# A change to a kernel

A Trainium2 kernel in raw Bass. Each change is traced through the code before it is run; then its result is given, and at the end why.

## The inputs

From the reference program:

~~~python
D_MODEL = 1024
BATCH = 1
SEQ = 256
DEPTH = 2
ROPE_THETA = 500000.0
NORM_EPS = 1e-6
LN_EPS = 1e-5
Q_BLOCK = 128
N_EVEN = (DEPTH + 1) // 2
N_ODD = DEPTH // 2
A_WIDTH = D_MODEL // 2
A_QK_DIM = 64
A_HEADS = A_WIDTH // (2 * A_QK_DIM)
A_V_DIM = 2 * A_QK_DIM
A_ROT = A_QK_DIM // 4
B_WIDTH = D_MODEL // 2
B_GROUPS = 4
B_GROUP_CH = B_WIDTH // B_GROUPS
B_CHUNK = 128
EVEN_IN = 3 * A_WIDTH + 2 * B_WIDTH
C_WIDTH = D_MODEL // 2
C_WINDOWS = (2, 4, 8, 16)
C_GROUPS = len(C_WINDOWS)
C_GROUP_CH = C_WIDTH // C_GROUPS
D_HEADS = 8
D_NOPE = 64
D_ROPE = 32
D_V = 64
D_Q_RANK = 384
D_KV_RANK = 256
D_WIDTH = D_HEADS * D_V
ODD_IN = C_WIDTH + D_Q_RANK + D_KV_RANK + D_ROPE
FFN_DENSE = 2816
N_EXPERTS = 8
TOP_K = 2
FFN_EXPERT = 3584
kernel_name = "hybrid_diffattn_sgu_pool_mla_moe"
~~~

The reference program's inputs, by name, type and shape:

~~~text
x: float32 [1, 256, 1024]
norm_mix_even: float32 [1, 1024]
w_in_even: float32 [1, 1024, 2560]
lam_q1: float32 [1, 64]
lam_k1: float32 [1, 64]
lam_q2: float32 [1, 64]
lam_k2: float32 [1, 64]
subln_g: float32 [1, 128]
sgu_ln_g: float32 [1, 512]
sgu_ln_b: float32 [1, 512]
sgu_w: float32 [1, 4, 128, 128]
sgu_b: float32 [1, 4, 128]
w_out_even: float32 [1, 1024, 1024]
norm_ffn_even: float32 [1, 1024]
ffn_wg: float32 [1, 1024, 2816]
ffn_wu: float32 [1, 1024, 2816]
ffn_wd: float32 [1, 2816, 1024]
norm_mix_odd: float32 [1, 1024]
w_in_odd: float32 [1, 1024, 1184]
pool_w: float32 [1, 4, 128, 128]
pool_scale: float32 [1, 512]
q_norm_g: float32 [1, 384]
w_uq: float32 [1, 384, 768]
kv_norm_g: float32 [1, 256]
w_ukv: float32 [1, 256, 1024]
w_out_odd: float32 [1, 1024, 1024]
norm_ffn_odd: float32 [1, 1024]
router: float32 [1, 1024, 8]
moe_wg: float32 [1, 8, 1024, 3584]
moe_wu: float32 [1, 8, 1024, 3584]
moe_wd: float32 [1, 8, 3584, 1024]
final_norm: float32 [1024]
~~~

## The kernel

This version passes the check below. Parts that the changes do not touch are left out, as marked.

~~~python
import math
from contextlib import ExitStack
import numpy as np
import concourse.bass as bass
from concourse import mybir
F32 = mybir.dt.float32
F32R = mybir.dt.float32r
I32 = mybir.dt.int32
ALU = mybir.AluOpType
ACT = mybir.ActivationFunctionType
AX = mybir.AxisListType
P = 128
D = 1024
S = 256
T = S // P
# ... lines 16 to 18 left out
MAPS = 8
# ... lines 20 to 25 left out
NE, FE = 8, 3584
FB = FE // 512
SLOTS = P
EXTRA = 2 * S // (SLOTS + 1)
ITEMS = NE + EXTRA
NEG = -1e30
CQ, CKV = 384, 256
WINDOWS = (2, 4, 8, 16)
CONST = {}
# ... lines 35 to 40 left out
def constants():
# ... lines 42 to 48 left out
    lower8 = (np.arange(NE)[None, :] < np.arange(NE)[:, None]).astype(np.float32).reshape(-1)
    parts = dict(ident=np.eye(P), causal=np.where(i[None, :] <= i[:, None], 0.0, NEG),
                 iota=np.tile(i, (P, 1)), before=(i[:, None] < i[None, :]), ones=np.ones((P, P)),
                 ropeA=rope(2 * A_HALF), ropeD=rope(2 * D_HALF),
                 lower8=np.tile(lower8, (P, 1)), iota8=np.tile(np.arange(NE), (P, 1)))
# ... lines 54 to 64 left out
        self.src, self.shape, self.quantum = src, shape, quantum
# ... lines 66 to 70 left out
def trunk(nc, A, consts_d, bands_d, out):
    units, groups = [], {}
    def add(name, src, shape, quantum):
# ... lines 74 to 76 left out
    def add_out(name, w):
        rows = w[512 * (name == "oe"):512 * (name == "oe") + 512, :].rearrange("(c p) n -> p c n", p=P)
        parts = 1 if name == "oe" else 2
# ... lines 80 to 90 left out
    def add_down(f):
        w = widths[f]
        rows = A["ffn_wd"][0][512 * f:512 * f + w, :].rearrange("(c p) n -> p c n", p=P)
# ... lines 94 to 146 left out
    with ExitStack() as ctx:
        def sbuf(name, shape, dt=F32, on=ctx):
            return on.enter_context(nc.sbuf_tensor(name, [P] + list(shape), dt))
        def sem(name):
            return ctx.enter_context(nc.semaphore(name))
# ... lines 152 to 157 left out
        slot_of = sbuf("slot_of", [T, ITEMS + 1])
        gate_of = sbuf("gate_of", [T, ITEMS])
        active = ctx.enter_context(nc.sbuf_tensor("active", [1, ITEMS + 1], I32))
        expert = ctx.enter_context(nc.sbuf_tensor("expert", [1, ITEMS], I32))
        xn = sbuf("xn", [T, D])
# ... lines 163 to 173 left out
        row_f = sbuf("row_f", [T, 2])
        row_of = ctx.enter_context(nc.sbuf_tensor("row_of", [P, T, 2], I32))
        gate_kept = sbuf("gate_kept", [T, 2])
# ... lines 177 to 208 left out
        pool_s = sbuf("pool_s", [4], on=odd)
        c_hi = sbuf("c_hi", [5, S], F32R, on=odd)
        c_lo = sbuf("c_lo", [5, S], F32R, on=odd)
# ... lines 212 to 230 stand in the diff
        hT_hi = sbuf("hT_hi", [2, 4, P], F32R)
        hT_lo = sbuf("hT_lo", [2, 4, P], F32R)
        y_lo = sbuf("y_lo", [D], F32R)
        pick = sbuf("pick", [T, SLOTS])
        pickT = sbuf("pickT", [S], F32R)
        ring_b = sbuf("ring_b", [RING2 - RING1, 4096])
# ... lines 237 to 242 stand in the diff
        pooledT = qf[:, :, :, :].rearrange("p t m d -> p (t m d)")[:, 0:4 * S].rearrange("p (g s) -> p g s", g=4)
        qf_junk = qf[:, :, :, :].rearrange("p t m d -> p t (m d)")
        ps = ctx.enter_context(nc.psum_tensor("ps", [P, 8, 512], F32))
        flat = ps[:, :, :].rearrange("p b n -> p (b n)")
        xs = nc.dram_tensor("xs", (ITEMS + 1, P, D), F32, kind="Internal").ap()
        def st(name, k=0, n=None):
            at, w = dict(SSQ=(0, 8), MS=(8, 8), ROOT=(16, 8), NEGMAX=(24, 8), ESUM=(32, 8), MAX=(40, 8), EINV=(48, 8),
                         SUM=(56, 2), NEGMU=(58, 2), VSQ=(60, 2), LDOT=(62, 2), LEXP=(64, 2), NLAM=(66, 1), TMP=(67, 1),
                         JUNK=(68, 1), MARK=(69, 1), LEFT=(70, 1), NEGMAX1=(72, 8), ESUM1=(80, 8),
                         EINV1=(88, 8), RSTD=(96, 2), LNBIAS=(98, 2), RSTDQK=(100, 4),
                         SUBC=(104, 1), TABLE=(105, 1))[name]
            return stats[:, at + k:at + k + (w if n is None else n)]
        def con(name):
            a, b = CONST[name]
            return table[:, a:b]
        ident = con("ident")
        def slot(s):
            return ring_a[:, s] if s < RING1 else ring_b[:, s - RING1]
        ident_in, const_in, x_in, lead_gain_in, grow_in, gain_in, even_in, bands_in, odd_in, rw_in = map(sem, (
            "ident_in", "const_in", "x_in", "lead_gain_in", "grow_in", "gain_in", "even_in", "bands_in", "odd_in", "rw_in"))
        loaded = [sem(f"loaded{s}") for s in range(RING2)]
        first_in = [sem(f"first_in{k}") for k in range(units[0].quanta - 1)]
        hi_done, lo_done, q_used = sem("hi_done"), sem("lo_done"), sem("q_used")
        t_ready = [sem("t_ready0"), sem("t_ready1")]
        t_free = [sem("t_free0"), sem("t_free1")]
        t_head, evacuated, kv_first = map(sem, ("t_head", "evacuated", "kv_first"))
        lead_gain_turned, lead_gain_done, gains_turned, gains_done = map(sem, (
            "lead_gain_turned", "lead_gain_done", "gains_turned", "gains_done"))
        ssq_done, ms_done, root_done, rstd_done = map(sem, ("ssq_done", "ms_done", "root_done", "rstd_done"))
        dve_chain = sem("dve_chain")
        lam_dot, lam_exp, roped = sem("lam_dot"), sem("lam_exp"), sem("roped")
        mu_done, vsq_done, ln_ready, ln_step, ln_applied = map(sem, (
            "mu_done", "vsq_done", "ln_ready", "ln_step", "ln_applied"))
        sgu_masked, ob_done, oa_done, od_done = map(sem, ("sgu_masked", "ob_done", "oa_done", "od_done"))
        scored, sc_read, negmax, exped, combined, o_ready = map(sem, (
            "scored", "sc_read", "negmax", "exped", "combined", "o_ready"))
        diag_done, row_done, fgate = sem("diag_done"), sem("row_done"), sem("fgate")
        fsilu, fmul, f_head, f_done, down_added = map(sem, ("fsilu", "fmul", "f_head", "f_done", "down_added"))
        kpe_done = sem("kpe_done")
        h_done = sem("h_done")
        logits_done, top_done, top_exp, sel_done, routed = map(sem, (
# ... lines 284 to 289 stand in the diff
        picked, gathered, pickT_ready, pickT_done, xg_head, xg_rest = map(sem, (
            "picked", "gathered", "pickT_ready", "pickT_done", "xg_head", "xg_rest"))
        silu_done, mul_done, hT_ready, hT_head, hT_rest = map(sem, (
            "silu_done", "mul_done", "hT_ready", "hT_head", "hT_rest"))
        y_head, y_rest, scattered, added, last_added = map(sem, (
            "y_head", "y_rest", "scattered", "added", "last_added"))
        y_half, scale_ready, out_ready, out_ready1, stored = map(sem, (
# ... lines 297 to 306 left out
        def _(sp):
# ... lines 308 to 311 left out
            per = lead.shape[0] // lead.quanta
            for k in range(lead.quanta):
                sp.dma_start(slot(0)[:, k * lead.quantum:(k + 1) * lead.quantum].rearrange("p (c n) -> p c n", c=per),
                             lead.src[:, per * k:per * (k + 1)]).then_inc(
                                 first_in[k] if k < lead.quanta - 1 else loaded[0], 16)
            sp.dma_start(table[:, P:CONSTS], consts_d[:, P:CONSTS]).then_inc(const_in, 16)
            for u, unit in enumerate(units):
# ... lines 319 to 323 left out
                sp.dma_start(slot(u % RING1)[:, 0:unit.size].rearrange("p (c n) -> p c n", c=unit.shape[0]),
                             unit.src).then_inc(loaded[u % RING1], 16)
# ... lines 326 to 344 left out
            def load_tokens(n):
                sp.wait_ge(xs_in, 16 * 2 * T)
                sp.wait_ge(gathered, 2 * n)
                sp.dma_start(xg_rows[:, :], xs[n]).then_inc(xg_loaded, 16)
            def keep_rows(n):
                sp.wait_ge(y_out, 2 * n + 3)
                sp.dma_start(xs[n], y_kept).then_inc(y_stored, 16)
# ... lines 352 to 366 left out
            sp.wait_ge(routed, 1)
# ... lines 368 to 374 left out
            for t in range(T):
                sp.wait_ge((out_ready, out_ready1)[t], 1)
                sp.dma_start(out[0].rearrange("(t p) d -> p t d", p=P)[:, t], xn[:, t, :]).then_inc(stored, 16)
            sp.wait_ge(stored, 16 * T)
        @block.gpsimd
        def _(pool):
# ... lines 381 to 394 left out
            pool.affine_select(out=sgu_w[:, :, :], in_=sgu_w[:, :, :], compare_op=ALU.is_ge, fill=0.0, base=0,
# ... lines 396 to 398 left out
            for t in range(T):
                vg = proj[:, t, 2048:2560]
                pool.tensor_scalar(vg, vg, st("ROOT", t, 1), st("LNBIAS", t, 1), ALU.mult, ALU.add).then_inc(ln_step, 1)
# ... lines 402 to 404 left out
                pool.tensor_tensor(vg, vg, gain[:, 512:1024], ALU.add).then_inc(ln_applied, 1)
# ... lines 406 to 410 left out
            pool.dma_start(pool_w[:, :, :], A["pool_w"][0].rearrange("g c d -> c g d")).then_inc(odd_in, 16)
            with nc.allow_non_contiguous_dma("512 words, once"):
                pool.dma_start(pool_s[:, :], A["pool_scale"][0].rearrange("(g d) -> d g", d=P)).then_inc(odd_in, 16)
# ... lines 414 to 421 stand in the diff
                for n in range(2):
                    pool.indirect_dma_start(xs.rearrange("n p d -> (n p) d"),
                                            bass.IndirectOffsetOnAxis(row_of[:, t, n:n + 1], 0), tokens[:, t, :],
                                            None).then_inc(xs_in, 16)
            pool.wait_ge(xs_in, 16 * 2 * T)
            pool.wait_ge(gathered, 2)
            pool.wait_ge(y_stored, 16 * (NE - 1) + 1)
            for n in range(2):
                if n:
                    pool.wait_ge(kept_added, T)
                for t in range(T):
                    pool.indirect_dma_start(tokens[:, t, :], None, xs.rearrange("n p d -> (n p) d"),
                                            bass.IndirectOffsetOnAxis(row_of[:, t, n:n + 1], 0)).then_inc(kept_in, 16)
        @block.scalar
        def _(act):
            split = [0]
            heads_made = [0]
            copy = nc.scalar.activation
# ... lines 440 to 444 left out
            def hi_upto(n):
                while split[0] < min(n, Q1):
# ... lines 447 to 455 left out
                    copy(w_hi[:, q % NQ, 0:w], slot(u % RING1)[:, k * w:(k + 1) * w], ACT.Copy).then_inc(hi_done, 1)
                    split[0] += 1
            def norm_sums(srcs, junk):
                for c, src in enumerate(srcs):
                    copy(junk[c], src, ACT.Square, accum_out=st("SSQ", c, 1)).then_inc(ssq_done, 1)
# ... lines 461 to 465 left out
            def root(n, w, at=0):
                act.wait_ge(ms_done, n)
                copy(st("ROOT", at, w), st("MS", at, w), ACT.Sqrt).then_inc(root_done, 1)
            def head(name, f, dst, chunks=2, base=0, g=None, each=None):
                k = fills[name] + f
                act.wait_ge(*filled(k))
                src = ps[:, fbank(k), 0:256 * chunks].rearrange("p (c s) -> p c s", c=chunks)
# ... lines 473 to 485 left out
            def evac(k, dst, src):
                act.wait_ge(*filled(k))
                copy(dst, src, ACT.Copy).then_inc(t_free[k % 2], 1)
# ... lines 489 to 492 left out
            def exponentials(L, ee, qt, maps):
                act.wait_ge(negmax, 2 * L + qt + 1)
                mine, neg, total = ((e_first, "NEGMAX", "ESUM"), (ee, "NEGMAX1", "ESUM1"))[qt]
# ... lines 496 to 540 left out
            copy(st("LEXP"), st("LDOT"), ACT.Exp).then_inc(lam_exp, 1)
# ... lines 542 to 588 left out
            for f, w in enumerate(widths):
# ... lines 590 to 594 left out
                copy(x, x, ACT.Silu).then_inc(fsilu, 1)
# ... lines 596 to 599 left out
                copy(f_hi[:, f % 2, 0:c, :], x, ACT.Copy).then_inc(f_head, 1)
# ... lines 601 to 644 left out
            for t in range(T):
                act.wait_ge(*((kv_first, 1) if t == 0 else (q_used, end("ukv"))))
                src = flat[:, 2048 * (1 - t):2048 * (1 - t) + 1024].rearrange("p (m d) -> p m d", m=MAPS)
# ... lines 648 to 662 left out
            for t in range(T):
                ins = copy(proj2[:, t, 0:512], ps[:, 2 + t, :], ACT.Copy, scale=st("RSTD", t, 1))
# ... lines 665 to 670 left out
            for f in range(4):
# ... lines 672 to 675 left out
                copy(xt_hi[:, f, :], ps[:, 6 + k % 2, 0:256], ACT.Copy, scale=pool_s[:, f:f + 1]).then_inc(t_head, 1)
# ... lines 677 to 682 left out
                evac(k, eT2[:, f // 2, 4 * (f % 2):4 * (f % 2) + 4, :],
                     ps[:, 6 + k % 2, :].rearrange("p (m s) -> p m s", m=4))
            hi_upto(b + 7)
            head_tile("od", 0)
# ... lines 687 to 692 stand in the diff
            evac(fills["router"], xT[:, 0:2, :], ps[:, 6 + fills["router"] % 2, :].rearrange("p (c s) -> p c s", c=2))
            act.wait_ge(h_done, 4)
            half_sums(1, (0,))
            k = fills["router"] + 2
# ... lines 697 to 700 left out
            copy(wts[:, :, 1:2], wts[:, :, 0:1], ACT.Exp).then_inc(top_exp, 1)
            assert split[0] == Q1
            def expert_head(i, q):
                j, k = q // 4, q % 4
                if k == 0:
                    fills_before = U1 // RING1 if j % RING2 < RING1 else 0
                    act.wait_ge(loaded[j % RING2], 16 * (fills_before + UI // RING2 * i + j // RING2 + 1))
                act.wait_ge(q_used, Q1 + QI * i + q - NQ + 1)
# ... lines 709 to 718 stand in the diff
                    act.wait_ge(q_used, Q1 + QI * (i + 1))
                nc.scalar.activation(y_kept[:, 512 * half:512 * half + 512], ps[:, 4 + half, :],
                                     ACT.Copy).then_inc(y_out, 1)
            def y_heads(i):
                for half in range(2):
# ... lines 724 to 727 left out
                    nc.scalar.activation(y_hi[:, 512 * half:512 * half + 512], ps[:, 4 + half, :],
                                         ACT.Copy).then_inc(y_head, 1)
            def item_heads(i, start, by_product):
# ... lines 731 to 737 left out
                def hT_heads(f):
                    act.wait_ge(hT_ready, FB * i + f + 1)
                    nc.scalar.activation(hT_hi[:, f % 2], ps[:, 7, :].rearrange("p (c s) -> p c s", c=4),
                                         ACT.Copy).then_inc(hT_head, 1)
                for f in range(FB):
                    if f:
                        heads_ahead(("gate", f))
# ... lines 745 to 750 left out
                    if by_product and f == 3:
                        act.wait_ge(pickT_ready, i - NE + 2)
                        nc.scalar.activation(pickT[:, :], ps[:, 6, 0:S], ACT.Copy).then_inc(pickT_done, 1)
# ... lines 754 to 756 left out
                if not by_product:
                    gathered_heads(i + 1)
                if not by_product:
                    heads_upto(QI + NQ)
                    y_rows(i, 0)
                    heads_upto(QI + NQ + 1)
                    y_rows(i, 1)
# ... lines 764 to 772 stand in the diff
                item_heads(i, AHEAD, False)
            item_heads(NE - 1, AHEAD, True)
            act.wait_ge(routed, 1)
            extra_count = act.value_load(active[0:1, 0:1], min_val=0, max_val=EXTRA)
            with act.Fori(NE, ITEMS) as i:
                with act.If(extra_count + NE - i > 0):
                    y_heads(i - 1)
                    gathered_heads(i)
                    item_heads(i, 0, True)
            copy(st("TABLE"), ident[:, 0:1], ACT.Sqrt)
# ... lines 783 to 789 left out
            copy(xn[:, 1, :], xn[:, 1, :], ACT.Copy, scale=st("ROOT", 1, 1)).then_inc(out_ready1, 1)
        @block.vector
        def _(dve):
# ... lines 793 to 795 left out
            def link(ins):
                chain[0] += 1
                ins.then_inc(dve_chain, 1)
                dve.wait_ge(dve_chain, chain[0])
            def lo_upto(n):
                while split[0] < min(n, Q1):
# ... lines 802 to 805 left out
                    v.tensor_tensor(w_lo[:, q % NQ, 0:w], slot(u % RING1)[:, k * w:(k + 1) * w],
                                    w_hi[:, q % NQ, 0:w].bitcast(F32), ALU.subtract).then_inc(lo_done, 1)
# ... lines 808 to 811 left out
            def mean_eps(w, width, eps=NORM_EPS, src="SSQ"):
                v.tensor_scalar(st("MS", 0, w), st(src, 0, w), 1.0 / width, eps, ALU.mult, ALU.add).then_inc(ms_done, 1)
# ... lines 814 to 826 left out
            def rest(name, f, dst, chunks=2, base=0, g=None, each=None):
# ... lines 828 to 830 left out
                src = ps[:, fbank(k), 0:256 * chunks].rearrange("p (c s) -> p c s", c=chunks)
# ... lines 832 to 843 left out
            def rest_tile(name, t, each=None):
# ... lines 845 to 847 left out
                src = ps[:, 6 + k % 2, :].rearrange("p (c s) -> p c s", c=4)
# ... lines 849 to 855 left out
            def rope(x, tab, half, G, tmp):
                a, _ = CONST[tab]
# ... lines 858 to 870 left out
            def evac(k, dst, src):
                dve.wait_ge(*filled(k))
                v.tensor_copy(dst, src).then_inc(t_free[k % 2], 1)
# ... lines 874 to 878 left out
            def scores0(L, scale, bank):
                dve.wait_ge(scored, 3 * L + 1)
                v.scalar_tensor_tensor(out=e_first, in0=ps[:, bank:bank + 2, :].rearrange("p b (m k) -> p (b m) k", k=P),
                                       scalar=scale, in1=causal, op0=ALU.mult, op1=ALU.add).then_inc(sc_read, 1)
# ... lines 883 to 885 left out
            def scores1(L, ee, scale, bank, half):
# ... lines 887 to 890 left out
                v.scalar_tensor_tensor(out=mine[:, :, P:S], in0=sc[:, :, P:S], scalar=scale, in1=causal[:, 0:4, :],
                                       op0=ALU.mult, op1=ALU.add).then_inc(sc_read, 1)
# ... lines 893 to 897 left out
            def combine(ee, qt):
                dve.wait_ge(exped, qt + 1)
                inv, total = (("EINV", "ESUM"), ("EINV1", "ESUM1"))[qt]
# ... lines 901 to 910 left out
            def residual(half, done, banks, scale=False):
                dve.wait_ge(q_used, done)
                for t in range(T):
                    hb = h[:, t, 512 * half:512 * half + 512]
                    src = ps[:, banks[t] + half * (banks[2]), :]
# ... lines 916 to 1033 left out
            row = rrow[:, :].rearrange("p (u s) -> p u s", u=1)
            for f, w in enumerate(widths):
# ... lines 1036 to 1050 left out
                v.tensor_tensor(f_lo[:, f % 2, 0:c, :], x, f_hi[:, f % 2, 0:c, :].bitcast(F32),
                                ALU.subtract).then_inc(f_done, 1)
# ... lines 1053 to 1071 left out
            v.tensor_scalar(st("MS", 2, 2), st("SSQ", 2, 2), 1.0 / CKV, NORM_EPS, ALU.mult, ALU.add).then_inc(ms_done, 1)
# ... lines 1073 to 1076 left out
            v.tensor_copy(kf[:, :, :, D_NOPE:D_QK], kpe.to_broadcast([P, T, MAPS, 2 * D_HALF])).then_inc(kpe_done, 1)
# ... lines 1078 to 1101 left out
            for f in range(4):
# ... lines 1103 to 1105 left out
                v.scalar_tensor_tensor(out=xt_lo[:, f, :], in0=ps[:, 6 + k % 2, 0:256], scalar=pool_s[:, f:f + 1],
                                       in1=xt_hi[:, f, :].bitcast(F32), op0=ALU.mult,
                                       op1=ALU.subtract).then_inc(t_free[k % 2], 1)
# ... lines 1109 to 1130 left out
            v.tensor_tensor(rwg[:, :, :], rw[:, :, :], gcol[:, GCOLS["norm_ffn_odd"]:GCOLS["norm_ffn_odd"] + KC].rearrange(
                "p (c u) -> p c u", u=1).to_broadcast([P, KC, NE]), ALU.mult).then_inc(rwg_done, 1)
# ... lines 1133 to 1154 left out
            lower = con("lower8").rearrange("p (a b) -> p a b", a=NE)
            for t in range(T):
                mine = lg[:, t, :].rearrange("p (a u) -> p a u", u=1).to_broadcast([P, NE, NE])
                other = lg[:, t, :].rearrange("p (u b) -> p u b", u=1).to_broadcast([P, NE, NE])
                v.tensor_tensor(cmp1[:, t], other, mine, ALU.is_gt)
                ins = v.tensor_tensor(cmp2[:, t], other, mine, ALU.is_equal)
            link(ins)
            both = con("lower8").rearrange("p (u c) -> p u c", u=1).to_broadcast([P, T, NE * NE])
            flat1, flat2 = (c[:, :, :, :].rearrange("p t a b -> p t (a b)") for c in (cmp1, cmp2))
            link(v.tensor_tensor(flat2, flat2, both, ALU.mult))
            link(v.tensor_tensor(flat1, flat1, flat2, ALU.add))
            link(v.reduce_sum(rank[:, :, :], cmp1[:, :, :, :], AX.X))
            v.tensor_scalar(sel[:, :, :], rank[:, :, :], 2.0, None, ALU.is_lt).then_inc(sel_done, 1)
# ... lines 1168 to 1172 left out
            v.memset(slot_of[:, :, ITEMS:ITEMS + 1], -1.0)
            link(v.memset(expert[0:1, 0:NE], 0))
            k = fills["prefix"]
            dve.wait_ge(*filled(k))
            v.tensor_copy(over[:, 2, :], ps[:, 6 + k % 2, 16:24])
            link(v.tensor_scalar(place[:, :, :], ps[:, 6 + k % 2, 0:T * NE].rearrange("p (t n) -> p t n", t=T), 1.0, None,
# ... lines 1179 to 1245 stand in the diff
                v.tensor_tensor(w_lo[:, (Q1 + q) % NQ, 0:1024], slot(j % RING2)[:, 1024 * k:1024 * k + 1024],
                                w_hi[:, (Q1 + q) % NQ, 0:1024].bitcast(F32), ALU.subtract).then_inc(lo_done, 1)
            def choose(n):
# ... lines 1249 to 1259 stand in the diff
                    dve.wait_ge(kept_added, T)
                v.scalar_tensor_tensor(out=h[:, t, :], in0=tokens[:, t, :], scalar=gate_kept[:, t, n:n + 1], in1=h[:, t, :],
                                       op0=ALU.mult, op1=ALU.add).then_inc(kept_added, 1)
            def y_rests(n, half):
                dve.wait_ge(y_head, 2 * n + half + 1)
                v.tensor_tensor(y_lo[:, 512 * half:512 * half + 512], ps[:, 4 + half, :],
                                y_hi[:, 512 * half:512 * half + 512].bitcast(F32),
                                ALU.subtract).then_inc(y_rest, 1)
            def add_rows(i, n, signal, half):
                cols = slice(512 * half, 512 * half + 512)
                dve.wait_ge(scattered, 2 * n + half + 1)
                for t in range(T):
                    v.scalar_tensor_tensor(out=h[:, t, cols], in0=ps[:, 2 * (t + 1) + half, :],
                                           scalar=gate_of[:, t, bass.ds(i, 1)], in1=h[:, t, cols],
                                           op0=ALU.mult, op1=ALU.add).then_inc(signal, 1)
            def with_gain(half, after):
                cols = slice(512 * half, 512 * half + 512)
                dve.wait_ge(last_added, after)
                v.tensor_tensor(xn[:, 1, cols], h[:, 1, cols], gain[:, cols], ALU.mult).then_inc(scale_ready, 1)
            def item_rests(i, start, by_product, kept=False):
# ... lines 1280 to 1286 left out
                def hT_rests(f):
                    dve.wait_ge(hT_head, FB * i + f + 1)
                    v.tensor_tensor(hT_lo[:, f % 2], ps[:, 7, :].rearrange("p (c s) -> p c s", c=4),
                                    hT_hi[:, f % 2].bitcast(F32), ALU.subtract).then_inc(hT_rest, 1)
                for f in range(FB):
                    if f:
                        rests_ahead(("gate", f))
# ... lines 1294 to 1301 left out
                    if kept and f >= 3:
# ... lines 1303 to 1305 left out
                if not by_product:
                    rests_upto(QI)
                    gathered_rests(i + 1)
                    rests_upto(QI + AHEAD)
                else:
                    rests_upto(QI)
# ... lines 1312 to 1327 stand in the diff
            extra_count = dve.value_load(active[0:1, 0:1], min_val=0, max_val=EXTRA)
            with dve.Fori(NE, ITEMS) as i:
                with dve.If(extra_count + NE - i > 0):
# ... lines 1331 to 1333 left out
                    gathered_rests(i)
                    item_rests(i, 0, True)
            dve.wait_ge(gain_in, 16 * 4)
            dve.wait_ge(y_stored, 16 * (NE - 1) + 1)
# ... lines 1338 to 1345 left out
            link(v.tensor_tensor(st("SSQ", 0, 2), st("SSQ", 0, 2), st("SSQ", 2, 2), ALU.add))
# ... lines 1347 to 1349 left out
            v.scalar_tensor_tensor(out=xn[:, 0, :], in0=h[:, 0, :], scalar=st("ROOT", 0, 1),
                                   in1=gain[:, :], op0=ALU.mult, op1=ALU.mult).then_inc(out_ready, 1)
        @block.tensor
        def _(pe):
# ... lines 1354 to 1367 left out
            def keep_pace(n, bank, w):
                for _ in range(n):
                    pe.matmul(ps[:, bank, 0:w], ident, table[:, 0:w], start=True, stop=True)
# ... lines 1371 to 1438 left out
            pe.transpose(ps[:, 5, 0:KC], grow[0:KC, :], ident[0:KC, 0:KC]).then_inc(lead_gain_turned, 1)
# ... lines 1440 to 1447 left out
            for kq in range(4):
# ... lines 1449 to 1452 left out
                if kq == 0:
                    pe.wait_ge(grow_in, 16 * 6)
                    pe.transpose(ps[:, 4, 0:NG], grow[0:NG, :], ident[0:NG, 0:NG]).then_inc(gains_turned, 1)
# ... lines 1456 to 1561 left out
            def ffn_up(f, name):
                w, part, base = widths[f], int(name == "up"), 4 if f == 1 else 0
# ... lines 1564 to 1773 left out
            for f in range(2, 4):
                turn("router", f, h_chunk)
            keep_pace(2, 5, 256)
# ... lines 1777 to 1783 stand in the diff
            o = ps[:, 6 + k % 2, :]
            pe.matmul(o[:, 0:NE], before, sel[:, 0, :], start=True, stop=True)
            pe.matmul(o[:, NE:2 * NE], before, sel[:, 1, :], start=True, stop=False)
# ... lines 1787 to 1793 stand in the diff
                    pe.wait_ge(xg_loaded, 16 * n)
                else:
                    pe.wait_ge(picked, 1)
                for c in range(KC):
                    o = ps[:, c // 4, P * (c % 4):P * (c % 4 + 1)]
                    if moved:
                        ins = pe.transpose(o, xg_rows[:, P * c:P * (c + 1)], ident)
# ... lines 1801 to 1804 left out
                    if c % 4 == 3:
                        ins.then_inc(gathered, 1)
            def gate_up(i, part, quanta_of, first, f):
                for kq in quanta_of:
                    q = 4 * first + kq
                    if f == 0 and part == 0 and kq in (0, 2):
                        pe.wait_ge(xg_rest, 2 * i + 1 + kq // 2)
                    pe.wait_ge(lo_done, Q1 + QI * i + q + 1)
                    for c in range(2):
                        kc = 2 * kq + c
                        ins = three(ps[:, 2 * (f % 2) + part, :], xg_hi[:, kc, :], xg_lo[:, kc, :], (Q1 + q) % NQ,
                                    512 * c, 512 * c + 512, kc == 0, kc == KC - 1)
                    ins.then_inc(q_used, 1)
            def item(i, by_product):
# ... lines 1819 to 1834 left out
                for f in range(FB):
# ... lines 1836 to 1847 left out
                    if f == 2 and by_product:
                        pe.wait_ge(picked, i - NE + 3)
# ... lines 1850 to 1888 left out
            pe.wait_ge(routed, 1)
# ... lines 1890 to 1912 left out
~~~

## The check

Each version is built for the chip and then run in the instruction-level simulator with its race detector on. The run must end, and the outputs must be finite and agree with the reference within bounds. A version can fail by a data race, a semaphore race, a deadlock, NaN or inf, wrong values, a read of memory that it has not written, or a refusal by the build. The simulator fills memory that was never written with NaN and refuses most reads of bytes that still belong to an earlier tile.

## Change 1, to the kernel above

~~~diff
--- before.py
+++ after.py
@@ -212,19 +212,6 @@
         odd.close()
         route = ExitStack()
         xT = sbuf("xT", [KC, S], on=route)
-        lg = sbuf("lg", [T, NE], on=route)
-        top = sbuf("top", [T, 8], on=route)
-        cmp1 = sbuf("cmp1", [T, NE, NE], on=route)
-        cmp2 = sbuf("cmp2", [T, NE, NE], on=route)
-        rank = sbuf("rank", [T, NE], on=route)
-        sel = sbuf("sel", [T, NE], on=route)
-        gate = sbuf("gate", [T, NE], on=route)
-        gtmp = sbuf("gtmp", [T, NE], on=route)
-        place = sbuf("place", [T, NE], on=route)
-        over = sbuf("over", [4, NE], on=route)
-        wts = sbuf("wts", [T, 4], on=route)
-        rows = sbuf("rows", [T, ITEMS], on=route)
-        valid = sbuf("valid", [T, ITEMS], on=route)
         route.close()
         xg_hi = sbuf("xg_hi", [KC, P], F32R)
         xg_lo = sbuf("xg_lo", [KC, P], F32R)
@@ -237,6 +224,18 @@
         g_act = xn[:, 0, 0:512]
         g_mul = xn[:, 0, 512:1024]
         y_kept = xn[:, 1, :]
+        taken = [0]
+        def small(*shape):
+            a = taken[0]
+            taken[0] += math.prod(shape)
+            flat_part = xn[:, 1, a:taken[0]]
+            if len(shape) == 2:
+                return flat_part.rearrange("p (a b) -> p a b", a=shape[0])
+            return flat_part.rearrange("p (a b c) -> p a b c", a=shape[0], b=shape[1])
+        lg, top, rank, sel, gate, gtmp, place = (small(T, NE) for _ in range(7))
+        cmp1, cmp2 = small(T, NE, NE), small(T, NE, NE)
+        over, wts = small(4, NE), small(T, 4)
+        rows, valid, more = small(T, ITEMS), small(T, ITEMS), small(T, 1)
         e_first = xn[:, 0, :].rearrange("p (m k) -> p m k", m=MAPS)
         kf = xn[:, :, 0:768].rearrange("p t (m d) -> p t m d", m=MAPS)
         bands = eT2[:, :, :, :].rearrange("p t m q -> p (t m q)")[:, 0:4 * 384].rearrange("p (g s) -> p g s", g=4)
@@ -284,6 +283,7 @@
             "logits_done", "top_done", "top_exp", "sel_done", "routed"))
         rwg_done = sem("rwg_done")
         xn_done = sem("xn_done")
+        weighted, pool_chain = sem("weighted"), sem("pool_chain")
         zeroed, xs_cleared, rows_done, xs_in, xg_loaded = map(sem, (
             "zeroed", "xs_cleared", "rows_done", "xs_in", "xg_loaded"))
         y_out, y_stored, kept_in, kept_added = map(sem, ("y_out", "y_stored", "kept_in", "kept_added"))
@@ -414,8 +414,88 @@
             pool.wait_ge(zeroed, 1)
             pool.dma_start(xs.rearrange("n p d -> p n d"), zeros[:, :].rearrange("p (u d) -> p u d", u=1).to_broadcast(
                 [P, ITEMS + 1, D])).then_inc(xs_cleared, 16)
+            g = nc.gpsimd
+            settled = [0]
+            def settle(ins):
+                settled[0] += 1
+                ins.then_inc(pool_chain, 1)
+                pool.wait_ge(pool_chain, settled[0])
+            def total(dst, parts, op=ALU.add):
+                settle(g.tensor_tensor(dst, parts[0], parts[1], op))
+                for part in parts[2:]:
+                    settle(g.tensor_tensor(dst, dst, part, op))
+            lower = con("lower8").rearrange("p (a b) -> p a b", a=NE)
+            def gates():
+                pool.wait_ge(weighted, 1)
+                for n in range(2):
+                    settle(g.tensor_scalar(gtmp[:, :, :], rank[:, :, :], float(n), None, ALU.is_equal))
+                    dst = gate if n == 0 else gtmp
+                    settle(g.tensor_tensor(dst[:, :, :], gtmp[:, :, :], wts[:, :, 2 + n:3 + n].to_broadcast([P, T, NE]), ALU.mult))
+                settle(g.tensor_tensor(gate[:, :, :], gate[:, :, :], gtmp[:, :, :], ALU.add))
+                g.tensor_copy(gate_of[:, :, 0:NE], gate[:, :, :])
+            def extras():
+                settle(g.tensor_scalar(over[:, 0, :], over[:, 2, :], float(SLOTS), None, ALU.is_gt))
+                o_row = over[:, 0, :].rearrange("p (u b) -> p u b", u=1)
+                settle(g.tensor_tensor(cmp1[:, 0], o_row.to_broadcast([P, NE, NE]), lower, ALU.mult))
+                total(over[:, 1, :], [cmp1[:, 0, :, b] for b in range(NE)])
+                g.tensor_scalar(place[:, :, :], slot_of[:, :, 0:NE], -float(SLOTS), None, ALU.add)
+                one = cmp2[:, 0, 0:EXTRA, :]
+                nth = con("iota8")[:, 0:EXTRA].rearrange("p (x u) -> p x u", u=1).to_broadcast([P, EXTRA, NE])
+                settle(g.tensor_tensor(one, over[:, 1, :].rearrange("p (u b) -> p u b", u=1).to_broadcast([P, EXTRA, NE]),
+                                     nth, ALU.subtract))
+                settle(g.tensor_scalar(one, one, 0.0, None, ALU.is_equal))
+                settle(g.tensor_tensor(one, one, o_row.to_broadcast([P, EXTRA, NE]), ALU.mult))
+                total(over[:, 3, 0:EXTRA], [cmp2[:, 0, 0:EXTRA, b] for b in range(NE)])
+                which = con("iota8").rearrange("p (u b) -> p u b", u=1).to_broadcast([P, EXTRA, NE])
+                settle(g.tensor_tensor(cmp2[:, 1, 0:EXTRA, :], one, which, ALU.mult))
+                total(over[0:1, 0, 0:1], [over[0:1, 3, x:x + 1] for x in range(EXTRA)])
+                total(over[:, 2, 0:EXTRA], [cmp2[:, 1, 0:EXTRA, b] for b in range(NE)])
+                g.tensor_copy(active[0:1, 0:1], over[0:1, 0, 0:1])
+                g.tensor_copy(expert[0:1, NE:ITEMS], over[0:1, 2, 0:EXTRA])
+                for src, dst in ((place, slot_of), (gate, gate_of)):
+                    for t in range(T):
+                        row = src[:, t, :].rearrange("p (u b) -> p u b", u=1).to_broadcast([P, EXTRA, NE])
+                        ins = g.tensor_tensor(cmp1[:, t, 0:EXTRA, :], row, one, ALU.mult)
+                    settle(ins)
+                    total(dst[:, :, NE:ITEMS], [cmp1[:, :, 0:EXTRA, b] for b in range(NE)])
+                g.memset(st("JUNK"), 0.0).then_inc(routed, 1)
+            def token_rows():
+                slots = slot_of[:, :, 0:ITEMS]
+                g.tensor_scalar(valid[:, :, :], slots, 0.0, None, ALU.is_ge)
+                settle(g.tensor_scalar(rows[:, :, :], slots, float(SLOTS), None, ALU.is_lt))
+                settle(g.tensor_tensor(valid[:, :, :], valid[:, :, :], rows[:, :, :], ALU.mult))
+                nth = con("iota")[:, 0:ITEMS].rearrange("p (u n) -> p u n", u=1).to_broadcast([P, T, ITEMS])
+                settle(g.tensor_scalar(rows[:, :, :], nth, float(SLOTS), 1.0, ALU.mult, ALU.add))
+                settle(g.tensor_tensor(rows[:, :, :], rows[:, :, :], slots, ALU.add))
+                used = over[:, 3, 0:EXTRA].rearrange("p (u n) -> p u n", u=1).to_broadcast([P, T, EXTRA])
+                settle(g.tensor_tensor(valid[:, :, NE:ITEMS], valid[:, :, NE:ITEMS], used, ALU.mult))
+                settle(g.tensor_tensor(rows[:, :, :], rows[:, :, :], valid[:, :, :], ALU.mult))
+                places = [rows[:, :, n:n + 1] for n in range(ITEMS)]
+                total(row_f[:, :, 0:1], places)
+                most = row_f[:, :, 1:2]
+                settle(g.tensor_scalar(most, places[0], 0.0, None, ALU.add))
+                for part in places[1:]:
+                    settle(g.tensor_tensor(more, part, most, ALU.subtract))
+                    settle(g.tensor_scalar(more, more, 0.0, None, ALU.max))
+                    settle(g.tensor_tensor(most, most, more, ALU.add))
+                settle(g.tensor_tensor(row_f[:, :, 0:1], row_f[:, :, 0:1], row_f[:, :, 1:2], ALU.subtract))
+                g.tensor_scalar(row_of[:, :, :], row_f[:, :, :], -1.0, None, ALU.add).then_inc(rows_done, 1)
+            def kept_gates():
+                kept = NE - 1
+                for n in range(2):
+                    settle(g.tensor_tensor(valid[:, :, 0:kept], rows[:, :, 0:kept], row_f[:, :, n:n + 1].to_broadcast(
+                        [P, T, kept]), ALU.subtract))
+                    settle(g.tensor_scalar(valid[:, :, 0:kept], valid[:, :, 0:kept], 0.0, None, ALU.is_equal))
+                    settle(g.tensor_tensor(valid[:, :, 0:kept], valid[:, :, 0:kept], gate_of[:, :, 0:kept], ALU.mult))
+                    total(gate_kept[:, :, n:n + 1], [valid[:, :, m:m + 1] for m in range(kept)])
             pool.wait_ge(xn_done, T)
             gains((A["final_norm"], D))
+            pool.wait_ge(picked, 1)
+            gates()
+            extras()
+            token_rows()
+            kept_gates()
+            g.memset(st("LEFT"), 0.0).then_inc(y_stored, 1)
             pool.wait_ge(xs_cleared, 16)
             pool.wait_ge(rows_done, 1)
             for t in range(T):
@@ -687,6 +767,7 @@
             hi_upto(b + 8)
             head_tile("od", 1)
             hi_upto(end("oo_att", 0) + 3)
+            copy(st("TABLE"), ident[:, 0:1], ACT.Sqrt)
             act.wait_ge(h_done, 3)
             half_sums(0)
             hi_upto(Q1)
@@ -709,10 +790,13 @@
                 nc.scalar.activation(w_hi[:, (Q1 + q) % NQ, 0:1024], slot(j % RING2)[:, 1024 * k:1024 * k + 1024],
                                      ACT.Copy).then_inc(hi_done, 1)
             def gathered_heads(n):
-                for b in range(2):
-                    act.wait_ge(gathered, 2 * n + b + 1)
-                    nc.scalar.activation(xg_hi[:, 4 * b:4 * b + 4, :], ps[:, b, :].rearrange("p (c s) -> p c s", s=P),
-                                         ACT.Copy).then_inc(xg_head, 1)
+                act.wait_ge(gathered, 2 * (n + 1))
+                nc.scalar.activation(xg_hi[:, :, :], ps[:, 0:2, :].rearrange("p b (c s) -> p (b c) s", s=P),
+                                     ACT.Copy).then_inc(xg_head, 2)
+            def first_heads(b):
+                act.wait_ge(gathered, b + 1)
+                nc.scalar.activation(xg_hi[:, 4 * b:4 * b + 4, :], ps[:, b, :].rearrange("p (c s) -> p c s", s=P),
+                                     ACT.Copy).then_inc(xg_head, 1)
             def y_rows(i, half):
                 if half == 0:
                     act.wait_ge(y_stored, 16 * i + 1)
@@ -764,9 +848,9 @@
                     heads_upto(QI + AHEAD)
             for q in range(NQ - 1):
                 expert_head(0, q)
-            gathered_heads(0)
+            for b in range(2):
+                first_heads(b)
             copy(st("MARK"), ident[:, 0:1], ACT.Copy).then_inc(y_out, 1)
-            copy(st("LEFT"), ident[:, 0:1], ACT.Copy).then_inc(y_stored, 1)
             for q in range(NQ - 1, AHEAD):
                 expert_head(0, q)
             with act.Fori(0, NE - 1) as i:
@@ -1179,67 +1263,11 @@
                                  ALU.add))
             link(v.tensor_tensor(place[:, :, :], place[:, :, :], sel[:, :, :], ALU.mult))
             link(v.tensor_scalar(slot_of[:, :, 0:NE], place[:, :, :], -1.0, None, ALU.add))
-            def gates():
+            def weights():
                 dve.wait_ge(top_exp, 1)
                 link(v.tensor_scalar(wts[:, :, 2:3], wts[:, :, 1:2], 1.0, None, ALU.add))
                 link(v.reciprocal(wts[:, :, 2:3], wts[:, :, 2:3]))
-                link(v.tensor_tensor(wts[:, :, 3:4], wts[:, :, 1:2], wts[:, :, 2:3], ALU.mult))
-                for n in range(2):
-                    link(v.tensor_scalar(gtmp[:, :, :], rank[:, :, :], float(n), None, ALU.is_equal))
-                    dst = gate if n == 0 else gtmp
-                    link(v.tensor_tensor(dst[:, :, :], gtmp[:, :, :], wts[:, :, 2 + n:3 + n].to_broadcast([P, T, NE]), ALU.mult))
-                link(v.tensor_tensor(gate[:, :, :], gate[:, :, :], gtmp[:, :, :], ALU.add))
-                v.tensor_copy(gate_of[:, :, 0:NE], gate[:, :, :])
-            def extras():
-                link(v.tensor_scalar(over[:, 0, :], over[:, 2, :], float(SLOTS), None, ALU.is_gt))
-                o_row = over[:, 0, :].rearrange("p (u b) -> p u b", u=1)
-                link(v.tensor_tensor(cmp1[:, 0], o_row.to_broadcast([P, NE, NE]), lower, ALU.mult))
-                link(v.reduce_sum(over[:, 1, :], cmp1[:, 0], AX.X))
-                v.tensor_scalar(place[:, :, :], slot_of[:, :, 0:NE], -float(SLOTS), None, ALU.add)
-                one = cmp2[:, 0, 0:EXTRA, :]
-                nth = con("iota8")[:, 0:EXTRA].rearrange("p (x u) -> p x u", u=1).to_broadcast([P, EXTRA, NE])
-                link(v.tensor_tensor(one, over[:, 1, :].rearrange("p (u b) -> p u b", u=1).to_broadcast([P, EXTRA, NE]),
-                                     nth, ALU.is_equal))
-                link(v.tensor_tensor(one, one, o_row.to_broadcast([P, EXTRA, NE]), ALU.mult))
-                v.reduce_sum(over[:, 3, 0:EXTRA], one, AX.X)
-                which = con("iota8").rearrange("p (u b) -> p u b", u=1).to_broadcast([P, EXTRA, NE])
-                link(v.tensor_tensor(cmp2[:, 1, 0:EXTRA, :], one, which, ALU.mult))
-                v.reduce_sum(over[0:1, 0, 0:1], over[0:1, 3, 0:EXTRA], AX.X)
-                link(v.reduce_sum(over[:, 2, 0:EXTRA], cmp2[:, 1, 0:EXTRA, :], AX.X))
-                v.tensor_copy(active[0:1, 0:1], over[0:1, 0, 0:1])
-                v.tensor_copy(expert[0:1, NE:ITEMS], over[0:1, 2, 0:EXTRA])
-                for src, dst in ((place, slot_of), (gate, gate_of)):
-                    for t in range(T):
-                        row = src[:, t, :].rearrange("p (u b) -> p u b", u=1).to_broadcast([P, EXTRA, NE])
-                        ins = v.tensor_tensor(cmp1[:, t, 0:EXTRA, :], row, one, ALU.mult)
-                    link(ins)
-                    link(v.reduce_sum(dst[:, :, NE:ITEMS], cmp1[:, :, 0:EXTRA, :], AX.X))
-                v.memset(st("JUNK"), 0.0).then_inc(routed, 1)
-                dve.wait_ge(routed, 1)
-            def token_rows():
-                slots = slot_of[:, :, 0:ITEMS]
-                v.tensor_scalar(valid[:, :, :], slots, 0.0, None, ALU.is_ge)
-                link(v.tensor_scalar(rows[:, :, :], slots, float(SLOTS), None, ALU.is_lt))
-                link(v.tensor_tensor(valid[:, :, :], valid[:, :, :], rows[:, :, :], ALU.mult))
-                nth = con("iota")[:, 0:ITEMS].rearrange("p (u n) -> p u n", u=1).to_broadcast([P, T, ITEMS])
-                v.scalar_tensor_tensor(out=rows[:, :, :], in0=nth, scalar=float(SLOTS), in1=slots, op0=ALU.mult, op1=ALU.add)
-                used = over[:, 3, 0:EXTRA].rearrange("p (u n) -> p u n", u=1).to_broadcast([P, T, EXTRA])
-                link(v.tensor_tensor(valid[:, :, NE:ITEMS], valid[:, :, NE:ITEMS], used, ALU.mult))
-                link(v.scalar_tensor_tensor(out=rows[:, :, :], in0=rows[:, :, :], scalar=1.0, in1=valid[:, :, :], op0=ALU.add,
-                                            op1=ALU.mult))
-                for t in range(T):
-                    v.reduce_sum(row_f[:, t, 0:1], rows[:, t, :], AX.X)
-                    ins = v.reduce_max(row_f[:, t, 1:2], rows[:, t, :], AX.X)
-                link(ins)
-                link(v.tensor_tensor(row_f[:, :, 0:1], row_f[:, :, 0:1], row_f[:, :, 1:2], ALU.subtract))
-                v.tensor_scalar(row_of[:, :, :], row_f[:, :, :], -1.0, None, ALU.add).then_inc(rows_done, 1)
-            def kept_gates():
-                kept = NE - 1
-                for n in range(2):
-                    link(v.tensor_tensor(valid[:, :, 0:kept], rows[:, :, 0:kept], row_f[:, :, n:n + 1].to_broadcast(
-                        [P, T, kept]), ALU.is_equal))
-                    link(v.tensor_tensor(valid[:, :, 0:kept], valid[:, :, 0:kept], gate_of[:, :, 0:kept], ALU.mult))
-                    link(v.reduce_sum(gate_kept[:, :, n:n + 1], valid[:, :, 0:kept], AX.X))
+                v.tensor_tensor(wts[:, :, 3:4], wts[:, :, 1:2], wts[:, :, 2:3], ALU.mult).then_inc(weighted, 1)
             def expert_rest(i, q):
                 j, k = q // 4, q % 4
                 dve.wait_ge(hi_done, Q1 + QI * i + q + 1)
@@ -1249,11 +1277,14 @@
                 for t in range(T):
                     ins = v.tensor_scalar(pick[:, t, :], con("iota"), slot_of[:, t, bass.ds(n, 1)], None, ALU.is_equal)
                 ins.then_inc(picked, 1)
-            def gathered_rests(n, halves=range(2)):
-                for b in halves:
-                    dve.wait_ge(xg_head, 2 * n + b + 1)
-                    v.tensor_tensor(xg_lo[:, 4 * b:4 * b + 4, :], ps[:, b, :].rearrange("p (c s) -> p c s", s=P),
-                                    xg_hi[:, 4 * b:4 * b + 4, :].bitcast(F32), ALU.subtract).then_inc(xg_rest, 1)
+            def gathered_rests(n):
+                dve.wait_ge(xg_head, 2 * (n + 1))
+                v.tensor_tensor(xg_lo[:, :, :], ps[:, 0:2, :].rearrange("p b (c s) -> p (b c) s", s=P),
+                                xg_hi[:, :, :].bitcast(F32), ALU.subtract).then_inc(xg_rest, 2)
+            def first_rests(b):
+                dve.wait_ge(xg_head, b + 1)
+                v.tensor_tensor(xg_lo[:, 4 * b:4 * b + 4, :], ps[:, b, :].rearrange("p (c s) -> p c s", s=P),
+                                xg_hi[:, 4 * b:4 * b + 4, :].bitcast(F32), ALU.subtract).then_inc(xg_rest, 1)
             def kept_rows(n, t):
                 dve.wait_ge(kept_in, 16 * T * (n + 1))
                 if n:
@@ -1312,16 +1343,13 @@
             choose(0)
             for q in range(NQ - 2):
                 expert_rest(0, q)
-            gathered_rests(0, (0,))
+            first_rests(0)
             expert_rest(0, NQ - 2)
-            gathered_rests(0, (1,))
+            first_rests(1)
             expert_rest(0, NQ - 1)
-            gates()
-            extras()
-            token_rows()
+            weights()
             for q in range(NQ, AHEAD):
                 expert_rest(0, q)
-            kept_gates()
             with dve.Fori(0, NE - 1) as i:
                 item_rests(i, AHEAD, False)
             item_rests(NE - 1, AHEAD, True, kept=True)
@@ -1777,7 +1805,7 @@
             pe.wait_ge(*emptied(fills["router"] + 2))
             pe.wait_ge(*emptied(fills["router"] + 3))
             logits(4, KC).then_inc(logits_done, 1)
-            keep_pace(8, 5, 256)
+            keep_pace(5, 5, 256)
             k = fills["prefix"]
             pe.wait_ge(sel_done, 1)
             before, ones = con("before"), con("ones")
@@ -1787,7 +1815,7 @@
             pe.matmul(o[:, NE:2 * NE], ones, sel[:, 0, :], start=False, stop=True)
             pe.matmul(o[:, 2 * NE:3 * NE], ones, sel[:, 0, :], start=True, stop=False)
             pe.matmul(o[:, 2 * NE:3 * NE], ones, sel[:, 1, :], start=False, stop=True).then_inc(t_ready[k % 2], 1)
-            keep_pace(5, 5, 256)
+            keep_pace(3, 5, 256)
             pe.wait_ge(xn_done, 2)
             def gather(n, moved):
                 if moved:
~~~

### Trace

1. Hunks in order.
 - Route scratch: `lg` ... `valid` leave the `route` stack; `xT` stays.
 - `small` carves those names, plus `more`, from `xn[:, 1, :]`, the bytes of `y_kept`.
 - New semaphores `weighted` and `pool_chain`.
 - gpsimd gains `settle`, `total`, `gates`, `extras`, `token_rows` and `kept_gates`, then a memset of `LEFT` that increments `y_stored`.
 - scalar: an added Sqrt copy into `TABLE`; `gathered_heads` becomes one activation over banks 0-1 with `then_inc(xg_head, 2)`; `first_heads` serves item 0; the `LEFT` copy is gone.
 - vector: the routing functions and `dve.wait_ge(routed, 1)` are removed; `weights` is added; `gathered_rests` is fused with +2; `first_rests` is added.
 - tensor: `keep_pace` counts 8→5 and 5→3.

2. Sizes. EXTRA = 512 // 129 = 3 and ITEMS = 11. Seven arrays of 16 words are 112, `cmp1` and `cmp2` are 128 each (368), `over` 32 (400), `wts` 8 (408), `rows` and `valid` 22 each (452), `more` 2: 454 of 1024 columns. `top` was [T, 8] and NE = 8. The 3-D rearrange names a and b, so c follows. All are F32. The stack only loses scratch, so no space question arises.

3. Does another user of `xn[:, 1, :]` collide? Earlier views are `kf` (both t, columns 0:768) and older norms. `lg` is filled after the router logits, which follow the attention that used `kf`. The lines filling `lg` and the scratch of `half_sums` are left out. The later user is `y_rows`: its half 0 waits `act.wait_ge(y_stored, 16 * i + 1)`, at i = 0 the value 1. That 1 now comes only from the `LEFT` memset after `kept_gates`, whose last operation is settled. The first store adding 16 needs `y_out` 3, which is MARK plus two halves, so it cannot satisfy the wait early. At i = 1 the threshold 17 needs 1 + 16; at i = 6, 97. `g_act` and `g_mul` lie in `xn[:, 0]`, disjoint. The pool is done with the scratch before `y_kept` is written.

4. Do pool operands have producers? `picked` 1 comes from `choose(0)`, after the links that made `slot_of`, `place` and `over[:, 2]`. `weighted` comes from the multiplication filling `wts` column 3, after links on column 2 and after `top_exp`. `rank` is older on the same vector queue. `lower`, `iota` and `iota8` are table reads; the vector engine used the table before signalling `picked`. No operand is in PSUM, so the GPSIMD restriction is respected.

5. Are pool-to-pool dependences ordered? The Trainium skill's GPSIMD page warns that consecutive instructions do not synchronise the eight cores and asks for a semaphore wait when another core's partitions are read. Every elementwise operation here keeps its partitions, and nearly every result is settled as well. In the expansion loop `cmp1[:, 0]` carries no increment, but `settle(ins)` waits for `cmp1[:, 1]` behind it; each core processes its shares in order, so completion by all cores covers the earlier one. The same covers `place`, `valid` and the `gate_of` copy. `row_of` has `rows_done`, which the pool awaits before the DMAs; `xs_cleared` is kept.

6. Arithmetic. `total` over eight columns equals `reduce_sum`. `one` = (prefix − nth) == 0, times the overflow flag, equals the old form. `over[0:1, 0, 0:1]` is overwritten after the last read of `o_row`; `over[:, 2, 0:3]` is overwritten after its comparison was read. Rows: (128n + 1 + slot) · valid equals the old (128n + slot + 1) · valid. The maximum starts at place 0 and adds max(part − most, 0): with 5, 0, 300 it gives 5, 5, 300. The sum minus maximum is exact for these integers. Kept gates compare a zero difference, as before.

7. Which waits left with the vector code? `dve.wait_ge(routed, 1)` is gone, yet `dve.value_load(active...)` and `slot_of[..., ds(n)]` for n ≥ 8 read pool results. Is there an unordered read? Scalar passes `y_stored` ≥ 1 in item 0 before any item 1 head. Vector's rests of item 1 wait for `hi_done` or `xg_head` from scalar after that point. Thus every vector read from item 1 on follows the `LEFT` memset, hence `active`, `slot_of` and `gate_of`. `choose(0)` reads column 0, while the pool writes columns 8:11. `gate_kept` is additionally behind `kept_in` in `kept_rows`. The dependence is indirect but complete.

8. Deadlock? Pool waits for `xn_done`, `picked`, `weighted`. Vector reaches `weights` after NQ rests of item 0, fed by scalar heads, weight loads and PE use; gathering item 0 uses `pick`, not `xs`. `load_tokens` for later items waits for `xs_in`, which the pool produces afterwards. Scalar stalls at `gathered_heads(1)` without holding anything the pool needs, since `weights` precedes it on vector and needs only `top_exp`. SP's `routed` wait is met from the pool. No cycle appears.

9. Fused gathers. For n = 1 scalar waits `gathered` 4; `xg_head` goes 2→4; vector waits 4; `xg_rest` goes 2→4. PE's waits 2i+1 and 2i+2 are 3 and 4, both met by the single jump. Item 0 gives 1 then 2. Item 7 reaches 16; item 8, if active, 18. PE can reuse banks 0 and 1 only after each has been read. The rearrange merges b stride 512 with c stride 128 over four c, a uniform 128; the operands are [P, 8, 128]. Is +2 allowed from a compute instruction? The Trainium skill's overview says compute semaphores increment by 1, which is a residual build risk, though its wording does not show a builder refusing a larger amount.

10. Remaining. The `TABLE` copy reads `ident` and writes a private column. `MARK` keeps its increment. `JUNK` and `LEFT` are columns 68 and 70. The two edited `keep_pace` calls only write bank 5 with disposable products; fewer of them remove accesses. Two more semaphores stay well within the listed range.

11. Weighing: no certain fault emerges. The riskiest new access is the pool scratch in `y_kept`, closed by `act.wait_ge(y_stored, 16 * i + 1)` against the memset after `kept_gates`. The +2 increment and hidden scratch users leave some doubt; a pass is expected.

Verdict before the run: it passes the check (chance of passing: 77 in 100).

### Result

The version passed the check. It also gave the right result on a Trainium2 chip.

## Why change 1 passed

A near version deadlocked:

~~~text
DeadlockException: Deadlock detected!
simulate(): machine quiescent with 28 timeline(s) still parked — deadlock:
  core 0 I-2125: parked on SemWait { wait: SyncWait { sync_type: semaphore, id: 171, ant_name: Some("routed"), wait_mode: sem_ge_imm, wait_value: Some(1), wait_reg: None }, receive_overhead_ns: 4 }
  core 0 I-384: parked on SemWait { wait: SyncWait { sync_type: semaphore, id: 171, ant_name: Some("routed"), wait_mode: sem_ge_imm, wait_value: Some(1), wait_reg: None }, receive_overhead_ns: 0 }
[cut]
~~~

From that version to this one:

~~~diff
--- before.py
+++ after.py
@@ -459,5 +459,5 @@
                     settle(ins)
                     total(dst[:, :, NE:ITEMS], [cmp1[:, :, 0:EXTRA, b] for b in range(NE)])
-                settle(g.memset(st("JUNK"), 0.0))
+                g.memset(st("JUNK"), 0.0).then_inc(routed, 1)
             def token_rows():
                 slots = slot_of[:, :, 0:ITEMS]
~~~

It holds because `routed` kept a producer when the routing code moved from vector to gpsimd. The old producer, `v.memset(st("JUNK"), 0.0).then_inc(routed, 1)`, leaves with the vector block. Printed waits `wait_ge(routed, 1)` remain in the SP, scalar and tensor code. The line that satisfies them is now `g.memset(st("JUNK"), 0.0).then_inc(routed, 1)`, at the end of `extras`. The settled totals before it have already finished `slot_of` and `gate_of`, and complete after the copies into `active` and `expert`.

The near version had `settle(g.memset(st("JUNK"), 0.0))`. `settle` increments only `pool_chain`, so `routed` stayed at 0. The message shows exactly this: I-2125 and I-384 are parked on `routed` with wait value 1. It does not name their engines; they are likely two of those three waiters. That one line is the whole difference between the versions. The rule comes from the code and the message: a wait for 1 never ends if no instruction increments the semaphore.

The new scratch in `xn[:, 1, :]` is protected separately. `act.wait_ge(y_stored, 16 * i + 1)` holds the first `y_kept` write until the `LEFT` memset after `kept_gates`. Removing that protection: not run.

The trace in hindsight. The forecast was right. Step 3 closed the scratch reuse. Step 8 met the real risk only in "SP's `routed` wait is met from the pool"; the scalar and tensor waits were not listed.
Step 7 is false in "Scalar passes `y_stored` ≥ 1 in item 0 before any item 1 head": the printed order is `gathered_heads(i + 1)`, `heads_upto(QI + NQ)`, then `y_rows(i, 0)`. Its conclusion for `active`, `slot_of` and `gate_of` survives: `gathered_heads(1)` waits for `gathered` 4, which needs the tokens loaded after `xs_in`, whose DMAs are issued behind the pool's `settle` waits.
Step 3 on earlier users of `xn[:, 1]`, and step 9 on PE reuse of banks 0 and 1, rested partly on left-out lines. The result settles that the build takes `then_inc(xg_head, 2)`.

To carry over. When a block that signals a semaphore moves to another engine, list every remaining wait on that semaphore and find the increment in the new code; a helper that increments its own chain semaphore does not replace it.
